# A change to a kernel

A Trainium2 kernel in raw Bass. Each change is traced through the code before it is run; then its result is given, and at the end why.

## The inputs

From the reference program:

~~~python
D_MODEL = 1024
BATCH = 1
SEQ = 512
DEPTH = 2
D_MIX = D_MODEL
SSD_WIDTH = D_MIX // 2
SSD_HEADDIM = 64
SSD_HEADS = SSD_WIDTH // SSD_HEADDIM
SSD_GROUPS = 2
SSD_HEADS_PER_GROUP = SSD_HEADS // SSD_GROUPS
SSD_STATE = 128
SSD_XBC = SSD_WIDTH + 2 * SSD_GROUPS * SSD_STATE
CONV_WIDTH = 4
CHUNK = 128
ATTN_WIDTH = D_MIX - SSD_WIDTH
DIFF_HEAD_DIM = 64
DIFF_HEADS = ATTN_WIDTH // (2 * DIFF_HEAD_DIM)
DIFF_V_DIM = 2 * DIFF_HEAD_DIM
ATTN_QK = DIFF_HEADS * 2 * DIFF_HEAD_DIM
ATTN_V = DIFF_HEADS * DIFF_V_DIM
Q_BLOCK = 128
ROPE_THETA = 10000.0
D_FF = -(-(8 * D_MODEL) // (3 * 256)) * 256
IN_SPLITS = (SSD_WIDTH, SSD_XBC, SSD_HEADS, ATTN_QK, ATTN_QK, ATTN_V)
D_IN_PROJ = SSD_WIDTH + SSD_XBC + SSD_HEADS + 2 * ATTN_QK + ATTN_V
ALPHA = (2 * DEPTH) ** 0.25
BETA = (8 * DEPTH) ** -0.25
N_MOD = 6
EPS = 1e-5
kernel_name = 'hymba_ssd_diffattn_deepnorm_adaln'
_drawn_inputs = setup_inputs
def setup_inputs(seed: int = 0) -> dict:
    key = jax.random.key(seed)
    ks = jax.random.split(key, 22)
    f32 = jnp.float32
    L = DEPTH
    def nrm(k, shape, scale):
        return jax.random.normal(k, shape, f32) * scale
    x = nrm(ks[0], (BATCH, SEQ, D_MODEL), 1.0)
    c = nrm(ks[1], (BATCH, D_MODEL), 1.0)
    w_mod = nrm(ks[2], (L, D_MODEL, N_MOD * D_MODEL), 0.01)
    b_mod = nrm(ks[3], (L, N_MOD * D_MODEL), 0.01)
    w_in = nrm(ks[4], (L, D_MODEL, D_IN_PROJ), D_MODEL ** -0.5)
    conv_w = nrm(ks[5], (L, CONV_WIDTH, SSD_XBC), CONV_WIDTH ** -0.5)
    conv_b = nrm(ks[6], (L, SSD_XBC), 0.02)
    dt0 = jnp.exp(jax.random.uniform(ks[7], (L, SSD_HEADS), f32, math.log(1e-3), math.log(1e-1)))
    dt_bias = dt0 + jnp.log(-jnp.expm1(-dt0))
    a_log = jnp.log(jax.random.uniform(ks[8], (L, SSD_HEADS), f32, 1.0, 16.0))
    d_skip = 1.0 + nrm(ks[9], (L, SSD_HEADS), 0.02)
    ssd_norm_w = 1.0 + nrm(ks[10], (L, SSD_WIDTH), 0.02)
    lam_qk = nrm(ks[11], (L, 4, DIFF_HEAD_DIM), 0.1)
    attn_norm_w = 1.0 + nrm(ks[12], (L, DIFF_V_DIM), 0.02)
    w_out = nrm(ks[13], (L, D_MIX, D_MODEL), BETA * D_MIX ** -0.5)
    ln1_g = 1.0 + nrm(ks[14], (L, D_MODEL), 0.02)
    ln1_b = nrm(ks[15], (L, D_MODEL), 0.02)
    w_gate_up = nrm(ks[16], (L, D_MODEL, 2 * D_FF), D_MODEL ** -0.5)
    w_down = nrm(ks[17], (L, D_FF, D_MODEL), BETA * D_FF ** -0.5)
    ln2_g = 1.0 + nrm(ks[18], (L, D_MODEL), 0.02)
    ln2_b = nrm(ks[19], (L, D_MODEL), 0.02)
    return {'x': x, 'c': c, 'w_mod': w_mod, 'b_mod': b_mod, 'w_in': w_in,
            'conv_w': conv_w, 'conv_b': conv_b, 'dt_bias': dt_bias, 'a_log': a_log,
            'd_skip': d_skip, 'ssd_norm_w': ssd_norm_w, 'lam_qk': lam_qk,
            'attn_norm_w': attn_norm_w, 'w_out': w_out, 'ln1_g': ln1_g, 'ln1_b': ln1_b,
            'w_gate_up': w_gate_up, 'w_down': w_down, 'ln2_g': ln2_g, 'ln2_b': ln2_b}
def setup_inputs(seed=0):
    import zlib
    import numpy as np
    out = dict(_drawn_inputs(seed))
    spreads = {}
    factors = {'b_mod': 3.553, 'conv_b': 5.262, 'd_skip': 8.0, 'ssd_norm_w': 8.0, 'attn_norm_w': 8.0}
    for name, (base, spread) in spreads.items():
        noise = np.random.default_rng([zlib.crc32(name.encode()), seed]).standard_normal(out[name].shape)
        drawn = base * np.exp(spread * noise) if base else spread * noise
        out[name] = __import__('jax').numpy.asarray(drawn.astype(out[name].dtype))
    for name, factor in factors.items():
        out[name] = (out[name] * factor).astype(out[name].dtype)
    return out
~~~

## The kernel

This version passes the check below. Parts that the changes do not touch are left out, as marked.

~~~python
import math
from contextlib import ExitStack
import numpy as np
import concourse.bass as bass
from concourse import mybir
F32 = mybir.dt.float32
F32R = mybir.dt.float32r
BF16 = mybir.dt.bfloat16
ALU = mybir.AluOpType
ACT = mybir.ActivationFunctionType
AXX = mybir.AxisListType.X
P = 128
LAYERS = 2
D = 1024
SEQ = 512
CH = SEQ // P
KD = D // P
HEADS = 8
HDIM = 64
AH = 4
D_FF = 2816
FT = D_FF // P
EPS = 1e-5
# ... lines 24 to 39 stand in the diff
NPAR = 145
def mod_block(i):
    if i < 10:
        return 0, i
    if i < 22:
# ... lines 45 to 69 stand in the diff
        base = nc.sbuf_base
        base += -base % 32
        used = [0]
        def place(name, shape, dt, at=None):
            size = int(np.prod(shape[1:])) * (2 if dt == BF16 else 4)
            off = used[0] if at is None else at
            if at is None:
                used[0] += size + (-size) % 32
            return nc.alloc_sbuf_tensor_at(name, shape, dt, offset=base + off)
        KB = 1024
        xr = place("residual", [P, KD, SEQ], F32)
        h_hi = place("h_hi", [P, KD, SEQ], F32R)
        h_lo = place("h_lo", [P, KD, SEQ], F32R)
        F0 = used[0]
        used[0] += 88 * KB
        T0 = used[0]
# ... lines 86 to 88 left out
        conv_in = place("conv_in", [P, 8, SEQ + 3], F32, F0)
# ... lines 90 to 92 left out
        xsF = place("xsF", [P, 4, SEQ], F32, F0 + 32 * KB)
        zs = place("zs", [P, CH, SEQ], F32, F0 + 32 * KB)
        yt = place("y_tok", [P, CH, SEQ], F32, F0 + 40 * KB)
        bcF = place("bcF", [P, 4, SEQ], F32, F0 + 48 * KB)
        xs_tok = place("xs_tok", [P, CH, SEQ], F32, F0 + 56 * KB)
        y_hi = place("y_hi", [P, KD, SEQ], F32R, F0 + 48 * KB)
# ... lines 99 to 104 left out
        y_lo = place("y_lo", [P, KD, SEQ], F32R, F0 + 64 * KB)
# ... lines 106 to 110 left out
        s1 = place("s1", [P, SEQ], F32, T0)
        s2 = place("s2", [P, SEQ], F32, T0 + 2 * KB)
# ... lines 113 to 119 stand in the diff
        lamt = place("lamt", [P, LAYERS, 4, 64], F32, T0)
        lamp = place("lamp", [P, LAYERS, 2, 64], F32, T0 + 2 * KB)
# ... lines 122 to 126 left out
        ident, tri, maskf, ones = (cst[:, i * P:(i + 1) * P] for i in range(4))
# ... lines 128 to 130 left out
        prm = place("params", [P, LAYERS, NPAR], F32)
        modc = place("modc", [P, LAYERS, 48], F32)
# ... lines 133 to 135 left out
        wdt_hi = place("wdt_hi", [P, KD, HEADS], F32R)
        wdt_lo = place("wdt_lo", [P, KD, HEADS], F32R)
# ... lines 138 to 145 left out
        vecs = place("ln_vecs", [P, 6, KD], F32)
        (VGP, VS, VG, VB, VAG, VAB) = range(6)
        assert base + used[0] <= nc.sbuf_usable_end, (used[0], nc.sbuf_usable_end - base)
        ps = ctx.enter_context(nc.psum_tensor("ps", [P, 8, SEQ], F32))
        def sem(name):
            return ctx.enter_context(nc.semaphore(name))
# ... lines 152 to 161 left out
        bank_done = sem("bank_done")
# ... lines 163 to 170 left out
        mod_col = sem("mod_col")
        vec_ready = sem("vec_ready")
        h_hi_ready = sem("h_hi_ready")
        h_ready = sem("h_ready")
        xa_ready = sem("xa_ready")
        wdt_hi_ready = sem("wdt_hi_ready")
        wdt_ready = sem("wdt_ready")
        conv_raw = sem("conv_raw")
        pads_ready = sem("pads_ready")
        conv_lin = sem("conv_lin")
# ... lines 181 to 187 stand in the diff
        a_ready = sem("a_ready")
# ... lines 189 to 201 left out
        rope_done = sem("rope_done")
        pad_half = sem("pad_half")
        kpad_ready = sem("kpad_ready")
        v_ready = sem("v_ready")
        z_tanh = sem("z_tanh")
        z_ready = sem("z_ready")
        gated = sem("gated")
# ... lines 209 to 213 left out
        ys_hi = sem("ys_hi")
        ys_ready = sem("ys_ready")
# ... lines 216 to 230 left out
        ln_r = sem("ln_r")
# ... lines 232 to 248 left out
        def wait_loaded(eng, r, it=0, step=0):
            eng.wait_ge(raw_loaded[r % RING], 16 * (r // RING + 1) + (16 * step // RING) * it)
        def wait_used(eng, s, it=0):
            if s < 0:
                return
            l, u = divmod(s, UNITS)
            g, j, n = group_of(u)
# ... lines 256 to 262 stand in the diff
        block = ctx.enter_context(nc.Block())
        @block.sync
# ... lines 265 to 275 stand in the diff
                    sp.wait_ge(slab_split, r - RING + 1 + step * it)
# ... lines 277 to 286 left out
            def load_mod(r, lb, j, it=0, step=0, blk=0):
                room(r, it, step)
                src = w_mod[lb, 2 * j * P:2 * (j + 1) * P, :].rearrange("(k p) n -> p k n", p=P)
                sp.dma_start(raw[:, r % RING, :, :], src[:, :, bass.ds(blk * SEQ, SEQ)])\
                  .then_inc(raw_loaded[r % RING], 16)
            for r in range(4 * MOD_FRONT):
                load_mod(r, 0, r % 4, blk=r // 4)
            for l in range(LAYERS):
                if l:
                    sp.wait_ge(bank_done, 4 * NG * l)
                sp.dma_start(cosT[:, :], rope[0]).then_inc(rope_loaded, 16)
                sp.dma_start(sinT[:, :], rope[1]).then_inc(rope_loaded, 16)
# ... lines 299 to 307 stand in the diff
                with sp.Fori(0, MLP_G) as g:
# ... lines 309 to 323 left out
        def _(pe):
            def slab(l, u, act_hi, act_lo, ready, weights_move=False, bank_free=None, it=0):
                s = UNITS * l + u
                g, j, n = group_of(u)
                step = raw_step(l)
# ... lines 329 to 338 stand in the diff
                            trio = [(act_hi[:, k, cols], w_hi[:, c, kk, :]), (act_hi[:, k, cols], w_lo[:, c, kk, :]),
                                    (act_lo[:, k, cols], w_hi[:, c, kk, :])]
                        else:
# ... lines 342 to 350 stand in the diff
                    mmi.then_inc(slab_used, 1)
            def mod_reduce(i, it=0):
# ... lines 353 to 359 stand in the diff
                for j in range(4):
                    last = pe.matmul(ps[:, mod_bank(i), j:j + 1], macc[:, j * P:(j + 1) * P], ones[:, 0:1],
                                     start=True, stop=True)
# ... lines 363 to 375 stand in the diff
                pe.matmul(ps[:, 7, 64:96], ones, dts[:, DAA, :], start=True, stop=True).then_inc(cs_mm, 1)
            def ssd_first(l, c):
# ... lines 378 to 399 left out
            def ssd_second(l, c):
# ... lines 401 to 411 left out
                for g in range(2):
                    gd = slice(g * 256, (g + 1) * 256)
                    last = pe.matmul(ps[:, 6, gd], b_tok[:, c, g * P:(g + 1) * P], xdec[:, gd], start=True, stop=True)
# ... lines 415 to 423 stand in the diff
                n = (i + 1) * P
# ... lines 425 to 454 left out
            def step(l, t):
                if t < 16:
                    qk(l, t)
                if 1 <= t <= 16:
                    turn_w(l, t - 1)
                if 2 <= t <= 17:
                    pv(l, t - 2)
                if t >= 7 and t % 4 == 3:
                    i = (t - 7) // 4
                    pe.wait_ge(wt_ready, 16 * l + min(t, 16))
                    turn_o(l, i)
                    pe.wait_ge(yo_hi, CH * l + i + 1)
                    pe.wait_ge(yo_ready, CH * l + i + 1)
# ... lines 468 to 481 stand in the diff
                for i, src in enumerate((s1, s2)):
                    for c in range(CH):
                        last = pe.matmul(ps[:, 4, 4 * i + c:4 * i + c + 1], src[:, c * P:(c + 1) * P], meancol[:, :],
                                         start=True, stop=True)
                last.then_inc(ln_stats, 1)
            def ln_spread(n):
# ... lines 488 to 498 stand in the diff
            for l in range(LAYERS):
# ... lines 500 to 508 left out
                frees = {
                    1: lambda m: pe.wait_ge(conv_raw, 8 * l + m + 1),
                    2: lambda m: pe.wait_ge(conv_raw, 8 * l + 4 + m + 1),
# ... lines 512 to 540 stand in the diff
                    pe.wait_ge(h_ready, 8 * e + k + 1)
                def mlp_group(g, first):
                    def free(m):
                        sm = mlp_a if m < 2 else mlp_f
                        pe.wait_ge(sm, FT * l + m % 2 + 1 + 2 * (g - 1))
# ... lines 546 to 566 left out
        def _(act):
            chained = [0]
            def chain(ins):
                chained[0] += 1
                ins.then_inc(act_chain, 1)
                act.wait_ge(act_chain, chained[0])
# ... lines 573 to 580 left out
            def affine(e, k):
# ... lines 582 to 591 left out
                act.activation(h32[:, k % 2, :], xr[:, k, :], ACT.Identity, bias=vecs[:, VB, k:k + 1],
                               scale=vecs[:, VG, k:k + 1]).then_inc(h32_ready, 1)
                act.wait_ge(h32_ready, 8 * e + k + 1)
# ... lines 595 to 601 stand in the diff
                    act.wait_ge(conv_out, 8 * l + t - 1)
                src = xsF[:, t, :] if t < 4 else bcF[:, t - 4, :]
                act.activation(conv_th[:, t % 2, :], src, ACT.Tanh).then_inc(conv_tanh, 1)
            def qk_evac(l, t):
                act.wait_ge(bank_done, 4 * (NG * l + 2 + t // 4) + t % 4 + 1)
                dst = q[:, t, :] if t < 4 else kpad[:, 0, t - 4, :]
                act.activation(dst, ps[:, t % 4, :], ACT.Copy).then_inc(qk_raw, 1)
            def ssd_act(l, c):
                act.wait_ge(ssd_p1, CH * l + c + 1)
                act.activation(xs_tok[:, c, :], ps[:, 6, :], ACT.Copy)
                act.activation(b_tok[:, c, :], ps[:, 7, 256:512], ACT.Copy).then_inc(tok_copied, 1)
                if c:
                    act.wait_ge(m_ready, CH * l + c)
                for hh in range(HEADS):
                    col = c * HEADS + hh
                    last = act.activation(lm[:, hh, :], ps[:, 4 + hh // 4, (hh % 4) * P:(hh % 4 + 1) * P], ACT.Exp,
                                          bias=dts[:, DN, col:col + 1])
                last.then_inc(l_ready, 1)
# ... lines 620 to 651 left out
            def step(l, t):
                if 1 <= t <= 16:
                    wt_copy(l, t - 1)
                if t < 16:
                    exps(l, t)
                if t >= 5 and t % 4 == 1:
                    o_squares(l, (t - 5) // 4)
                if t >= 6 and t % 4 == 2:
                    i = (t - 6) // 4
                    root(att_v, CH * l + i + 1, att_y0, 4)
                if t >= 7 and t % 4 == 3:
                    yo_high(l, (t - 7) // 4)
            def squares(n, m):
                act.wait_ge(ln_r, 8 * n + m + 1)
                if m >= 2:
                    act.wait_ge(ln_s2, 7 * n + max(m - 2, 1))
                act.activation(sq[:, m % 2, :], xr[:, m, :], ACT.Square).then_inc(ln_sq, 1)
            def ln_head(n):
# ... lines 670 to 676 stand in the diff
                    act.activation(f_hi[:, bass.ds(2 * it + j, 1), :], h32[:, j:j + 1, :], ACT.Copy).then_inc(f_hi_ready, 1)
            act.dma_start(cvec, ccol).then_inc(c_loaded, 16)
            act.dma_start(cst[:, :], consts).then_inc(small_loaded, 16)
            act.dma_start(prm[:, :, :], par).then_inc(small_loaded, 16)
# ... lines 681 to 695 left out
            for l in range(LAYERS):
                for u in range(U_MLP):
# ... lines 698 to 703 left out
                    if u == 20:
# ... lines 705 to 711 stand in the diff
                        act.preload_act_table_set("natural_log_exp_and_others")
# ... lines 713 to 716 left out
                    if u == 0:
# ... lines 718 to 723 stand in the diff
# ... lines 724 to 728 left out
                    if u == 7:
                        act.wait_ge(cs_ready, l + 1)
# ... lines 731 to 757 stand in the diff
# ... lines 758 to 791 left out
        def _(pool):
            def rotate(l, t):
                src = q[:, t, :] if t < 4 else kpad[:, 0, t - 4, :]
                pool.wait_ge(qk_raw, 8 * l + t + 1)
                if t >= 2:
                    pool.wait_ge(rope_done, 8 * l + t - 1)
                for b in range(4):
                    o = b ^ 1
                    pool.dma_start(rot[32 * b:32 * b + 32, t % 2, :], src[32 * o:32 * o + 32, :])\
                        .then_inc(rot_dma[t % 2], 16)
            def pad(l, h):
                pool.wait_ge(rope_done, 8 * l + 4 + h + 1)
                pool.memset(kpad[64:128, 0, h, :], 0.0).then_inc(pad_half, 1)
                pool.wait_ge(pad_half, AH * l + h + 1)
                pool.memset(kpad[0:64, 1, h, :], 0.0).then_inc(kpad_ready, 1)
                pool.wait_ge(kpad_ready, AH * l + h + 1)
# ... lines 808 to 821 left out
            def next_residual(e, k):
# ... lines 823 to 825 left out
                else:
                    pool.tensor_scalar(xr[:, k, :], xr[:, k, :], vecs[:, VAG, k:k + 1], vecs[:, VAB, k:k + 1],
                                       ALU.mult, ALU.add).then_inc(xa_ready, 1)
            for k in range(KD):
                next_residual(0, k)
# ... lines 831 to 848 stand in the diff
# ... lines 849 to 855 left out
        def _(dve):
            chained = [0]
            def chain(ins, loop=0):
                chained[0] += 1
                ins.then_inc(dve_chain, 1)
                dve.wait_ge(dve_chain, chained[0] + loop)
            def split(l, u, it=0):
# ... lines 863 to 865 left out
                r = raw_of(l, u)
# ... lines 867 to 878 stand in the diff
                wait_loaded(dve, r, it, step)
# ... lines 880 to 887 left out
                dve.scalar_tensor_tensor(macc[:, :], raw[:, r % RING, 1, :], cvec[:, 2 * j + 1:2 * j + 2], macc[:, :],
                                         ALU.mult, ALU.add).then_inc(slab_split, 1)
            def mod_bias(i, it=0):
                lb, blk = mod_block(i)
                dve.wait_ge(mod_mm, i + 1 + it)
                dst = modc[:, lb, bass.ds(4 * it + 4 * blk, 4)]
# ... lines 894 to 916 stand in the diff
                    l = n // 2
                    dve.wait_ge(mod_col, 24)
                    gate = m[:, l, 40:48]
# ... lines 920 to 928 stand in the diff
                dve.tensor_scalar(vecs[:, VAG, :], g, ALPHA, None, ALU.mult)
                dve.tensor_scalar(vecs[:, VAB, :], b, ALPHA, None, ALU.mult)
                dve.tensor_tensor(vecs[:, VG, :], g, vecs[:, VS, :], ALU.mult)
                chain(dve.tensor_tensor(vecs[:, VB, :], b, vecs[:, VS, :], ALU.mult))
# ... lines 933 to 941 stand in the diff
                if m == 1:
                    dve.tensor_tensor(s1[:, :], xr[:, 0, :], xr[:, 1, :], ALU.add).then_inc(ln_s1, 1)
# ... lines 944 to 949 stand in the diff
                chain(dve.tensor_tensor(a, a, v0, ALU.mult))
# ... lines 951 to 976 left out
            def conv(l, t):
                dve.wait_ge(conv_raw, 8 * l + t + 1)
                if t == 0:
# ... lines 980 to 987 stand in the diff
                        chain(ins)
                ins.then_inc(conv_lin, 1)
            def conv_end(l, t):
                dve.wait_ge(conv_tanh, 8 * l + t + 1)
# ... lines 992 to 998 stand in the diff
# ... lines 999 to 1023 left out
            def ssd_mid(l, c):
                cs = slice(c * HEADS, (c + 1) * HEADS)
                if c == 0:
                    dve.wait_ge(cs_exp, l + 1)
                    chain(dve.tensor_tensor(dts[:, DDEC, :], dts[:, DDEC, :], dts[:, DT, :], ALU.mult))
                dve.wait_ge(tok_copied, CH * l + c + 1)
                dve.tensor_tensor(heads(xdt[:, :]), heads(xs_tok[:, c, :]), per_head(dts[:, DT, cs]), ALU.mult)
                dve.tensor_tensor(heads(xdec[:, :]), heads(xs_tok[:, c, :]), per_head(dts[:, DDEC, cs]), ALU.mult)\
                   .then_inc(xd_ready, 1)
                dve.wait_ge(l_ready, CH * l + c + 1)
                for g in range(2):
                    cb = ps[:, 7, g * P:(g + 1) * P].unsqueeze(1).to_broadcast([P, 4, P])
                    last = dve.tensor_tensor(mm[:, 4 * g:4 * g + 4, :], lm[:, 4 * g:4 * g + 4, :], cb, ALU.mult)
                last.then_inc(m_ready, 1)
# ... lines 1038 to 1100 left out
            def step(l, t):
                if 1 <= t <= 16:
                    combine(l, t - 1)
                if t < 16:
                    biggest(l, t)
                if t >= 5 and t % 4 == 1:
                    o_out(l, (t - 5) // 4)
                if t >= 6 and t % 4 == 2:
                    o_scale(l, (t - 6) // 4)
                if t >= 7 and t % 4 == 3:
                    yo_low(l, (t - 7) // 4)
            def mlp_end(l, it):
                for j in range(2):
# ... lines 1114 to 1120 stand in the diff
                for j in range(2):
                    dve.wait_ge(f_hi_ready, FT * l + j + 1 + 2 * it)
# ... lines 1123 to 1159 left out
            h_low(0, 1)
# ... lines 1161 to 1178 stand in the diff
                        else:
# ... lines 1180 to 1191 left out
                    if 5 <= u <= 12:
# ... lines 1193 to 1212 stand in the diff
                        newton(8)
                        dve.wait_ge(ssdw_loaded, 16 * (l + 1))
                        for c in range(CH):
                            for g in range(2):
                                gd = slice(g * 256, (g + 1) * 256)
                                last = dve.scalar_tensor_tensor(yt[:, c, gd], yt[:, c, gd],
# ... lines 1219 to 1235 stand in the diff
                if l == 0:
# ... lines 1237 to 1343 left out
~~~

## The check

Each version is built for the chip and then run in the instruction-level simulator with its race detector on. The run must end, and the outputs must be finite and agree with the reference within bounds. A version can fail by a data race, a semaphore race, a deadlock, NaN or inf, wrong values, a read of memory that it has not written, or a refusal by the build. The simulator fills memory that was never written with NaN and refuses most reads of bytes that still belong to an earlier tile.

## Change 1, to the kernel above

~~~diff
--- before.py
+++ after.py
@@ -24,16 +24,19 @@
 ALPHA = (2 * LAYERS) ** 0.25
 NEG = -1.0e30
 RING = 4
-GROUPS = ["xs", "bc", "q", "k", "v", "z", "out0", "out1"] + [f"mlp{g}" for g in range(FT // 2)] + ["down0", "down1"]
+GROUPS = ["xs", "bc", "q", "k", "v", "z", "out_s0", "out_s1", "out_a0", "out_a1"] + \
+    [f"mlp{g}" for g in range(FT // 2)] + ["down0", "down1"]
 NG = len(GROUPS)
+G_OUT, G_MLP = GROUPS.index("out_s0"), GROUPS.index("mlp0")
 MLP_G = FT // 2
 U_MLP = 32
+U_OUT = 24
 U_DOWN = U_MLP + 4 * MLP_G
 DOWN_SLABS = FT // 2
 UNITS = U_DOWN + 2 * DOWN_SLABS
 MOD_BLOCKS = 12
 MOD_FRONT = 4
-MOD_A_UNITS = 12
+MOD_A = [2] * 4 + [1] * 8 + [0] * 17 + [2, 2, 4]
 MOD_DOWN = 12
 C_BMOD, C_LN1G, C_LN1B, C_LN2G, C_LN2B = 0, 48, 56, 64, 72
 C_CONVW, C_CONVB, C_ATTNW, C_DTB, C_ALOG, C_DSKIP = 80, 112, 120, 121, 129, 137
@@ -45,25 +48,44 @@
         return 1, i - 10
     return 0, i - 12
 def mod_bank(i):
-    return 6 if i < 10 else 7
+    return 6 if i < 8 else 7
 def raw_of(l, u):
     if u >= UNITS:
         return raw_of(l + 1, u - UNITS)
     if l == 0:
         front = 4 * MOD_FRONT
-        if u < MOD_A_UNITS:
-            return front + 3 * u
         if u < U_MLP:
-            return front + 2 * MOD_A_UNITS + u
+            return front + u + sum(MOD_A[:u])
         i = u - U_MLP
-        at = front + 2 * MOD_A_UNITS + U_MLP
+        at = front + sum(MOD_A) + U_MLP
         both = 4 * MLP_G + MOD_DOWN
         return at + 2 * i if i < both else at + both + i
     return raw_of(0, UNITS - 1) + 1 + u
+def mod_behind(u):
+    first = sum(MOD_A[:u])
+    n = MOD_A[u] if u < len(MOD_A) else 0
+    return [(MOD_FRONT + m // 4, m % 4, raw_of(0, u) + 1 + m - first) for m in range(first, first + n)]
+MOD_LAST = {i: (u, r) for u in range(len(MOD_A)) for i, j, r in mod_behind(u) if j == 3}
 def group_of(u):
+    if u < U_OUT:
+        return u // 4, u % 4, 4
+    if u < U_MLP:
+        return G_OUT + (u - U_OUT) // 2, (u - U_OUT) % 2, 2
     if u < U_DOWN:
-        return u // 4, u % 4, 4
+        return G_MLP + (u - U_MLP) // 4, u % 4, 4
     return NG - 2 + (u - U_DOWN) // DOWN_SLABS, (u - U_DOWN) % DOWN_SLABS, DOWN_SLABS
+BETWEEN = {8: [("dt", 0)]}
+for c in range(CH):
+    BETWEEN[26 + 3 * c] = [("first", c)]
+    BETWEEN[28 + 3 * c] = [("second", c)]
+AHEAD_OF_OUT = 10
+for t in range(AH * CH + 4):
+    at = 38 + t if t < AHEAD_OF_OUT else 2 * U_OUT + t - AHEAD_OF_OUT - 1
+    if t != AHEAD_OF_OUT:
+        BETWEEN.setdefault(min(at, 2 * (U_OUT + 4) - 1), []).append(("step", t))
+ROPE_AT = {13: [0, 1], 14: [2], 15: [3], 16: [4], 17: [5], 18: [6], 19: [7]}
+def between(u):
+    return BETWEEN.get(2 * u, []) + BETWEEN.get(2 * u + 1, [])
 def kernel_body(nc, xT, ccol, w_mod, w_in, w_out, w_gu, w_down, par, ssdw, lamqk, wdt, consts, rope, outT):
     ctx = ExitStack()
     with ctx:
@@ -113,7 +135,8 @@
         sq = place("sq", [P, 2, SEQ], F32, T0 + 4 * KB)
         diag = place("diag", [P, 2, CH, P], F32, T0 + 4 * KB)
         h32 = place("h32", [P, 2, SEQ], F32, T0 + 8 * KB)
-        rot = place("rot", [P, 2, SEQ], F32, T0)
+        dtF = place("dt_feature", [P, SEQ], F32, T0)
+        rot = place("rot", [P, 2, SEQ], F32, F0 + 80 * KB)
         state = place("state", [P, SEQ], F32, T0 + 4 * KB)
         prob = place("prob", [P, 2, 2, SEQ], F32, T0)
         wT = place("wT", [P, 2, CH, P], F32, T0 + 8 * KB)
@@ -181,7 +204,10 @@
         conv_tanh = sem("conv_tanh")
         conv_out = sem("conv_out")
         dt_mm = sem("dt_mm")
+        dt_copied = sem("dt_copied")
+        dt_turned = sem("dt_turned")
         dt_abs = sem("dt_abs")
+        out_half = sem("out_half")
         dt_exp = sem("dt_exp")
         dt_w = sem("dt_w")
         dt_ln = sem("dt_ln")
@@ -256,7 +282,7 @@
             if j == n - 1:
                 eng.wait_ge(bank_done, 4 * (NG * l + g + 1) + 4 * it)
             else:
-                before = (UNITS - NG) * l + (3 * g if u < U_DOWN else 3 * (NG - 2) + (n - 1) * (g - NG + 2))
+                before = (UNITS - NG) * l + u - j - g
                 eng.wait_ge(slab_used, before + j + 1 + 3 * it)
         def raw_step(l):
             return 8 if l == 0 else 4
@@ -265,11 +291,14 @@
         def _(sp):
             def w_src(l, u, it=0):
                 g, j, _ = group_of(u)
+                if g in (G_OUT + 2, G_OUT + 3):
+                    j += 2
                 rows = slice(2 * j * P, 2 * (j + 1) * P)
-                if u < 24:
+                if u < U_OUT:
                     return w_in[l, rows, g * SEQ:(g + 1) * SEQ].rearrange("(k p) n -> p k n", p=P)
                 if u < U_MLP:
-                    return w_out[l, rows, (g - 6) * SEQ:(g - 5) * SEQ].rearrange("(k p) n -> p k n", p=P)
+                    half = (g - G_OUT) % 2
+                    return w_out[l, rows, half * SEQ:(half + 1) * SEQ].rearrange("(k p) n -> p k n", p=P)
                 return w_down[l, rows, (g - NG + 2) * SEQ:(g - NG + 3) * SEQ].rearrange("(k p) n -> p k n", p=P)
             def room(r, it=0, step=0):
                 if r >= RING:
@@ -299,9 +328,9 @@
                 sp.dma_start(wdt_raw[:, :, :], wdt[l]).then_inc(wdt_loaded, 16)
                 for u in range(U_MLP):
                     load_w(l, u)
-                    if l == 0 and u < MOD_A_UNITS:
-                        for i in (2 * u, 2 * u + 1):
-                            load_mod(raw_of(0, u) + 1 + i % 2, 0, i % 4, blk=MOD_FRONT + i // 4)
+                    if l == 0:
+                        for i, j, r in mod_behind(u):
+                            load_mod(r, 0, j, blk=i)
                     if u == 24:
                         sp.wait_ge(rope_done, 8 * (l + 1))
                         sp.dma_start(ssdw_row[:, :], ssdw[l]).then_inc(ssdw_loaded, 16)
@@ -329,10 +358,11 @@
                 pe.wait_ge(slab_split, raw_of(l, u) + 1 + step * it)
                 c = s % RING
                 for kk in range(2):
-                    k = 2 * j + kk
+                    kg = 2 * j + kk
+                    k = kg + (4 if g in (G_OUT + 2, G_OUT + 3) else 0)
                     ready(k)
                     for m in range(4):
-                        if k == 0 and bank_free:
+                        if kg == 0 and bank_free:
                             bank_free(m)
                         cols = slice(m * P, (m + 1) * P)
                         if weights_move:
@@ -342,9 +372,9 @@
                             trio = [(w_hi[:, c, kk, cols], act_hi[:, k, :]), (w_hi[:, c, kk, cols], act_lo[:, k, :]),
                                     (w_lo[:, c, kk, cols], act_hi[:, k, :])]
                         for i, (stat, mov) in enumerate(trio):
-                            mmi = pe.matmul(ps[:, m, :], stat, mov, start=(k == 0 and i == 0),
-                                            stop=(k == 2 * n - 1 and i == 2))
-                        if k == 2 * n - 1:
+                            mmi = pe.matmul(ps[:, m, :], stat, mov, start=(kg == 0 and i == 0),
+                                            stop=(kg == 2 * n - 1 and i == 2))
+                        if kg == 2 * n - 1:
                             mmi.then_inc(bank_done, 1)
                     yield_after(l, u, kk)
                 if j < n - 1:
@@ -353,7 +383,7 @@
                 if i < MOD_FRONT:
                     r = 4 * i + 3
                 elif i < 10:
-                    r = raw_of(0, 2 * (i - MOD_FRONT) + 1) + 2
+                    r = MOD_LAST[i][1]
                 else:
                     r = raw_of(0, U_MLP + 4 * (i - 10) + 3) + 1
                 pe.wait_ge(slab_split, r + 1 + 8 * it)
@@ -363,13 +393,17 @@
                 last.then_inc(mod_mm, 1)
             def dt_project(l):
                 pe.wait_ge(wdt_ready, l + 1)
+                for k in range(KD):
+                    for i, (w, a) in enumerate([(wdt_hi, h_hi), (wdt_lo, h_hi), (wdt_hi, h_lo)]):
+                        last = pe.matmul(ps[0:HEADS, 7, :], w[:, k, :], a[:, k, :], start=(k == 0 and i == 0),
+                                         stop=(k == KD - 1 and i == 2))
+                last.then_inc(dt_mm, 1)
+            def dt_turn(l, _):
+                pe.wait_ge(dt_copied, l + 1)
                 for c in range(CH):
-                    for k in range(KD):
-                        tok = slice(c * P, (c + 1) * P)
-                        for i, (a, w) in enumerate([(h_hi, wdt_hi), (h_hi, wdt_lo), (h_lo, wdt_hi)]):
-                            last = pe.matmul(ps[:, 7, c * HEADS:(c + 1) * HEADS], a[:, k, tok], w[:, k, :],
-                                             start=(k == 0 and i == 0), stop=(k == KD - 1 and i == 2))
-                last.then_inc(dt_mm, 1)
+                    last = pe.transpose(ps[:, 7, c * HEADS:(c + 1) * HEADS], dtF[0:HEADS, c * P:(c + 1) * P],
+                                        ident[0:HEADS, 0:HEADS])
+                last.then_inc(dt_turned, 1)
             def cumsum(l):
                 pe.wait_ge(a_ready, l + 1)
                 pe.matmul(ps[:, 7, 32:64], tri, dts[:, DAA, :], start=True, stop=True)
@@ -415,9 +449,10 @@
                 last.then_inc(ssd_p2, 1)
             def qk(l, t):
                 i, h = divmod(t, AH)
+                if t < AH:
+                    pe.wait_ge(rope_done, 8 * l + AH + h + 1)
+                    pe.wait_ge(kpad_ready, AH * l + h + 1)
                 if t == 0:
-                    pe.wait_ge(rope_done, 8 * (l + 1))
-                    pe.wait_ge(kpad_ready, AH * (l + 1))
                     pe.wait_ge(ssd_d2, CH * (l + 1))
                 else:
                     pe.wait_ge(exp_done, 16 * l + t)
@@ -468,14 +503,9 @@
             def turn_ys(l):
                 for c in range(CH):
                     pe.wait_ge(ys_scaled, CH * l + c + 1)
-                    if c:
-                        pe.wait_ge(ys_hi, CH * l + c)
-                        pe.wait_ge(ys_ready, CH * l + c)
                     for j in range(4):
-                        last = pe.transpose(ps[:, 6, j * P:(j + 1) * P], yt[:, c, j * P:(j + 1) * P], ident)
+                        last = pe.transpose(ps[:, c, j * P:(j + 1) * P], yt[:, c, j * P:(j + 1) * P], ident)
                     last.then_inc(trs_mm, 1)
-                pe.wait_ge(ys_hi, CH * (l + 1))
-                pe.wait_ge(ys_ready, CH * (l + 1))
             def ln_sums(n):
                 pe.wait_ge(ln_s1, 7 * (n + 1))
                 pe.wait_ge(ln_s2, 7 * (n + 1))
@@ -488,11 +518,9 @@
                 for i in range(2):
                     pe.wait_ge(ln_diag, 2 * n + i + 1)
                     pe.matmul(ps[:, 5 + i, :], ones, diag[:, i, :, :], start=True, stop=True).then_inc(ln_rows, 1)
-            STEPS = {(21, 1): [0], (22, 0): [1], (22, 1): [2], (23, 0): [3], (23, 1): [4],
-                     (24, 0): [8], (24, 1): [9], (25, 0): [10], (25, 1): [11, 12, 13, 14, 15, 16, 17, 18, 19]}
             def yield_after(l, u, kk):
-                for t in STEPS.get((u, kk), []):
-                    step(l, t)
+                for what, t in BETWEEN.get(2 * u + kk, []):
+                    {"dt": dt_turn, "first": ssd_first, "second": ssd_second, "step": step}[what](l, t)
             pe.wait_ge(consts_ready, 1)
             for i in range(MOD_FRONT):
                 mod_reduce(i)
@@ -512,29 +540,28 @@
                     3: lambda m: pe.wait_ge(qk_raw, 8 * l + m + 1),
                     4: lambda m: pe.wait_ge(qk_raw, 8 * l + 4 + m + 1),
                     5: lambda m: pe.wait_ge(v_ready, CH * l + m + 1),
-                    6: lambda m: pe.wait_ge(z_ready, CH * l + m + 1),
-                    7: lambda m: pe.wait_ge(ln_r, 16 * l + m + 1),
+                    7: lambda m: pe.wait_ge(out_half, 8 * l + m + 1),
+                    8: lambda m: pe.wait_ge(out_half, 8 * l + 4 + m + 1),
+                    9: lambda m: pe.wait_ge(ln_r, 16 * l + m + 1),
                 }
                 for u in range(U_MLP):
-                    g = u // 4
-                    if l == 0 and u < 10 and u % 2 == 1 or (l == 0 and u == 0):
-                        mod_reduce(MOD_FRONT + (u + 1) // 2)
-                    if u == 24:
-                        for t in (5, 6, 7):
-                            step(l, t)
+                    g = group_of(u)[0]
+                    if l == 0:
+                        for i in MOD_LAST:
+                            if max(MOD_LAST[i][0] - 2, 0) == u:
+                                mod_reduce(i)
+                    if u == U_OUT:
+                        step(l, AHEAD_OF_OUT)
                         turn_ys(l)
-                    if u < 24:
+                    if u < U_OUT:
                         slab(l, u, h_hi, h_lo, h_tile if g == 0 else none, weights_move=GROUPS[g] in "vz",
                              bank_free=frees.get(g))
                     else:
-                        slab(l, u, y_hi, y_lo, y_tile, bank_free=frees[g])
+                        slab(l, u, y_hi, y_lo, y_tile, bank_free=frees.get(g))
                     if u == 3:
                         dt_project(l)
                     if u == 6:
                         cumsum(l)
-                    if 13 <= u <= 20:
-                        c = (u - 13) // 2
-                        (ssd_first if (u - 13) % 2 == 0 else ssd_second)(l, c)
                 ln_sums(2 * l)
                 ln_spread(2 * l)
                 def h2_tile(k, e=2 * l + 1):
@@ -595,7 +622,12 @@
                 act.activation(h_hi[:, k, :], h32[:, k % 2, :], ACT.Copy).then_inc(h_hi_ready, 1)
             def conv_evac(l, t):
                 act.wait_ge(bank_done, 4 * (NG * l + t // 4) + t % 4 + 1)
-                act.activation(conv_in[:, t, 3:SEQ + 3], ps[:, t % 4, :], ACT.Copy).then_inc(conv_raw, 1)
+                act.activation(conv_in[:, t, 3:SEQ + 3], ps[:, t % 4, :], ACT.Copy)
+                if t == 0:
+                    act.wait_ge(vec_ready, 1)
+                dst = xsF[:, t, :] if t < 4 else bcF[:, t - 4, :]
+                act.activation(dst, ps[:, t % 4, :], ACT.Identity, bias=prm[:, l, C_CONVB + t:C_CONVB + t + 1],
+                               scale=prm[:, l, C_CONVW + 4 * t + 3:C_CONVW + 4 * t + 4]).then_inc(conv_raw, 1)
             def conv_tanhs(l, t):
                 act.wait_ge(conv_lin, 8 * l + t + 1)
                 if t >= 2:
@@ -670,7 +702,7 @@
                 root(ln_v, n + 1, ln_y0, 4)
             def mlp_evac(l, it, last=False):
                 for j in range(2):
-                    act.wait_ge(bank_done, 4 * (NG * l + 8) + j + 1 + 4 * it)
+                    act.wait_ge(bank_done, 4 * (NG * l + G_MLP) + j + 1 + 4 * it)
                     act.activation(sq[:, j, :], ps[:, j, :], ACT.Tanh, scale=0.5).then_inc(mlp_th, 1)
                 for j in range(2):
                     act.wait_ge(mlp_f, FT * l + j + 1 + 2 * it)
@@ -705,7 +737,10 @@
                         for c in range(CH):
                             act.wait_ge(bank_done, 4 * (NG * l + 4) + c + 1)
                             act.activation(v[:, c, :], ps[:, c, :], ACT.Copy).then_inc(v_ready, 1)
-                    if u == 24:
+                    if u == 19:
+                        act.preload_act_table_set("natural_log_exp_and_others")
+                    if u == U_OUT:
+                        act.preload_act_table_set("exp_and_others")
                         for c in range(CH):
                             act.wait_ge(bank_done, 4 * (NG * l + 5) + c + 1)
                             act.activation(zs[:, c, :], ps[:, c, :], ACT.Tanh, scale=0.5).then_inc(z_tanh, 1)
@@ -718,6 +753,8 @@
                         act.wait_ge(wdt_loaded, 16 * (l + 1))
                         act.activation(wdt_hi[:, :, :], wdt_raw[:, :, :], ACT.Copy).then_inc(wdt_hi_ready, 1)
                     if u == 4:
+                        act.wait_ge(dt_mm, l + 1)
+                        act.activation(dtF[0:HEADS, :], ps[0:HEADS, 7, :], ACT.Copy).then_inc(dt_copied, 1)
                         act.preload_act_table_set("natural_log_exp_and_others")
                         act.wait_ge(dt_abs, l + 1)
                         act.activation(dts[:, DE, :], dts[:, DA, :], ACT.Exp, scale=-1.0).then_inc(dt_exp, 1)
@@ -731,27 +768,25 @@
                         act.activation(dts[:, DEA, :], dts[:, DCS, :], ACT.Exp)
                         act.activation(dts[:, DDEC, :], dts[:, DDEC, :], ACT.Exp)
                         act.activation(dts[:, DTOT, :], ps[:, 7, 64:96], ACT.Exp).then_inc(cs_exp, 1)
-                    if 14 <= u <= 20 and u % 2 == 0:
-                        ssd_act(l, (u - 14) // 2)
-                    for t in {21: [0], 22: [1, 2], 23: [3, 4], 24: [5]}.get(u, []):
-                        step(l, t)
-                    if u == 24:
+                    if u == U_OUT:
                         for c in range(CH):
                             act.wait_ge(gated, CH * l + c + 1)
                             for g in range(2):
                                 last = act.activation(zs[:, c, g * 256:(g + 1) * 256], yt[:, c, g * 256:(g + 1) * 256], ACT.Square,
                                                       accum_out=nrm[:, 5, 2 * c + g:2 * c + g + 1])
                             last.then_inc(gate_sq, 1)
-                        step(l, 6)
+                        step(l, AHEAD_OF_OUT)
                         root(ssd_v, l + 1, ssd_y0, 8)
-                        step(l, 7)
                         for c in range(CH):
                             act.wait_ge(trs_mm, CH * l + c + 1)
-                            act.activation(y_hi[:, 0:4, c * P:(c + 1) * P], ps[:, 6, :].rearrange("p (h t) -> p h t", h=4),
+                            act.activation(y_hi[:, 0:4, c * P:(c + 1) * P], ps[:, c, :].rearrange("p (h t) -> p h t", h=4),
                                            ACT.Copy).then_inc(ys_hi, 1)
-                    for t in {24: [8, 9], 25: [10, 11, 12, 13, 14, 15, 16, 17, 18, 19]}.get(u, []):
-                        step(l, t)
-                    if u == 28:
+                    for what, t in between(u):
+                        if what == "first":
+                            ssd_act(l, t)
+                        elif what == "step":
+                            step(l, t)
+                    if u == 30:
                         for m in range(4):
                             squares(2 * l, m)
                 hi(l, U_MLP + 3)
@@ -831,18 +866,20 @@
             for l in range(LAYERS):
                 pool.wait_ge(h_ready, 8 * (2 * l + 1))
                 pool.memset(conv_in[:, :, 0:3], 0.0).then_inc(pads_ready, 1)
-                for t in range(4):
+                for t in range(3):
                     rotate(l, t)
                 skip_term(l, 0)
+                rotate(l, 3)
                 skip_term(l, 1)
-                for t in range(4, 8):
-                    rotate(l, t)
-                    if t >= 6:
-                        pad(l, t - 6)
+                rotate(l, 4)
+                rotate(l, 5)
                 skip_term(l, 2)
-                pad(l, 2)
+                rotate(l, 6)
+                pad(l, 0)
                 skip_term(l, 3)
-                pad(l, 3)
+                rotate(l, 7)
+                for h in range(1, AH):
+                    pad(l, h)
                 for m in range(8):
                     sum_squares(2 * l, m)
                 for k in range(KD):
@@ -867,12 +904,11 @@
                 dve.wait_ge(hi_ready, s + 1 + 4 * it)
                 dve.tensor_tensor(w_lo[:, s % RING, :, :], raw[:, r % RING, :, :], w_hi[:, s % RING, :, :].bitcast(F32),
                                   ALU.subtract).then_inc(slab_split, 1)
-            def fold_mod(i, j, it=0, loop=0):
+            def fold_mod(i, j, it=0, loop=0, at=0):
                 if i < MOD_FRONT:
                     r = 4 * i + j
                 elif i < 10:
-                    m = 4 * (i - MOD_FRONT) + j
-                    r = raw_of(0, m // 2) + 1 + m % 2
+                    r = at
                 else:
                     r = raw_of(0, U_MLP + 4 * (i - 10) + j) + 1
                 step = 8
@@ -894,23 +930,23 @@
                 bias = prm[:, lb, bass.ds(4 * it + 4 * blk, 4)]
                 dve.tensor_tensor(dst, ps[:, mod_bank(i), 0:4], bias, ALU.add).then_inc(mod_col, 1)
             def mod_in_a(u):
-                if u >= MOD_A_UNITS:
-                    return
-                for m in (2 * u, 2 * u + 1):
-                    i, j = MOD_FRONT + m // 4, m % 4
-                    fold_mod(i, j)
-                    if j == 1 and i > MOD_FRONT:
+                for i, j, r in mod_behind(u):
+                    fold_mod(i, j, at=r)
+                    if j == 1 and i not in (MOD_FRONT, 8):
                         mod_bias(i - 1)
             def h_low(e, k):
                 dve.wait_ge(h_hi_ready, 8 * e + k + 1)
                 dve.tensor_tensor(h_lo[:, k, :], h32[:, k % 2, :], h_hi[:, k, :].bitcast(F32), ALU.subtract)\
                    .then_inc(h_ready, 1)
+            def gate_vector(n, gate):
+                if n:
+                    dve.wait_ge(xa_ready, 8 * (n + 1))
+                chain(dve.tensor_scalar(vecs[:, VGP, :], gate, 1.0, None, ALU.add))
             def vectors(e):
                 n = e - 1
                 m = modc
                 if n % 2 == 0:
                     l = n // 2
-                    dve.wait_ge(mod_col, 10)
                     gate, sc, sh = m[:, l, 16:24], m[:, l, 32:40], m[:, l, 24:32]
                     g, b = prm[:, l, C_LN1G:C_LN1G + KD], prm[:, l, C_LN1B:C_LN1B + KD]
                 else:
@@ -920,9 +956,10 @@
                     g, b = prm[:, l, C_LN2G:C_LN2G + KD], prm[:, l, C_LN2B:C_LN2B + KD]
                     if l + 1 < LAYERS:
                         sc, sh = m[:, l + 1, 8:16], m[:, l + 1, 0:8]
-                if n:
-                    dve.wait_ge(xa_ready, 8 * e)
-                chain(dve.tensor_scalar(vecs[:, VGP, :], gate, 1.0, None, ALU.add))
+                if n % 2:
+                    gate_vector(n, gate)
+                else:
+                    dve.wait_ge(mod_col, 10)
                 if n == 2 * LAYERS - 1:
                     return
                 chain(dve.tensor_scalar(vecs[:, VS, :], sc, 1.0, None, ALU.add))
@@ -933,9 +970,11 @@
                 dve.tensor_tensor(vecs[:, VB, :], vecs[:, VB, :], sh, ALU.add).then_inc(vec_ready, 1)
             def residual(n, m):
                 l, w = divmod(n, 2)
-                g = NG * l + (6 if w == 0 else NG - 2) + m // 4
+                g = NG * l + (G_OUT + 2 if w == 0 else NG - 2) + m // 4
                 dve.wait_ge(xa_ready, 8 * n + m + 1)
                 dve.wait_ge(bank_done, 4 * g + m % 4 + 1)
+                if w == 0 and m == 0:
+                    dve.wait_ge(out_half, 8 * (l + 1))
                 dve.scalar_tensor_tensor(xr[:, m, :], ps[:, m % 4, :], vecs[:, VGP, m:m + 1], xr[:, m, :], ALU.mult, ALU.add)\
                    .then_inc(ln_r, 1)
                 dve.wait_ge(ln_r, 8 * n + m + 1)
@@ -944,6 +983,11 @@
                 elif m > 1:
                     dve.wait_ge(ln_s1, 7 * n + m - 1)
                     dve.tensor_tensor(s1[:, :], s1[:, :], xr[:, m, :], ALU.add).then_inc(ln_s1, 1)
+            def residual_ssd(l, m):
+                dve.wait_ge(xa_ready, 16 * l + m + 1)
+                dve.wait_ge(bank_done, 4 * (NG * l + G_OUT + m // 4) + m % 4 + 1)
+                dve.scalar_tensor_tensor(xr[:, m, :], ps[:, m % 4, :], vecs[:, VGP, m:m + 1], xr[:, m, :], ALU.mult, ALU.add)\
+                   .then_inc(out_half, 1)
             def newton(w):
                 v0, y0, a = nrm[:, 0, 0:w], nrm[:, 2, 0:w], nrm[:, 3, 0:w]
                 chain(dve.tensor_tensor(a, y0, y0, ALU.mult))
@@ -980,8 +1024,6 @@
                     dve.wait_ge(pads_ready, l + 1)
                 dst = xsF[:, t, :] if t < 4 else bcF[:, t - 4, :]
                 w = prm[:, l, C_CONVW + 4 * t:C_CONVW + 4 * t + 4]
-                chain(dve.tensor_scalar(dst, conv_in[:, t, 3:SEQ + 3], w[:, 3:4], prm[:, l, C_CONVB + t:C_CONVB + t + 1],
-                                        ALU.mult, ALU.add))
                 for i in (2, 1, 0):
                     ins = dve.scalar_tensor_tensor(dst, conv_in[:, t, i:i + SEQ], w[:, i:i + 1], dst, ALU.mult, ALU.add)
                     if i:
@@ -992,7 +1034,7 @@
                 dst = xsF[:, t, :] if t < 4 else bcF[:, t - 4, :]
                 dve.scalar_tensor_tensor(dst, conv_th[:, t % 2, :], 1.0, dst, ALU.add, ALU.mult).then_inc(conv_out, 1)
             def dt_first(l):
-                dve.wait_ge(dt_mm, l + 1)
+                dve.wait_ge(dt_turned, l + 1)
                 bias = prm[:, l, C_DTB:C_DTB + HEADS].unsqueeze(1).to_broadcast([P, CH, HEADS])
                 chain(dve.tensor_tensor(dts[:, DU, :].rearrange("p (c h) -> p c h", c=CH),
                                         ps[:, 7, 0:32].rearrange("p (c h) -> p c h", c=CH), bias, ALU.add))
@@ -1114,7 +1156,7 @@
                     dve.wait_ge(mlp_th, FT * l + j + 1 + 2 * it)
                     dve.scalar_tensor_tensor(sq[:, j, :], sq[:, j, :], 1.0, ps[:, j, :], ALU.add, ALU.mult).then_inc(mlp_a, 1)
                 for j in range(2):
-                    dve.wait_ge(bank_done, 4 * (NG * l + 8) + 2 + j + 1 + 4 * it)
+                    dve.wait_ge(bank_done, 4 * (NG * l + G_MLP) + 2 + j + 1 + 4 * it)
                     dve.wait_ge(mlp_a, FT * l + j + 1 + 2 * it)
                     dve.scalar_tensor_tensor(h32[:, j, :], sq[:, j, :], 0.5, ps[:, 2 + j, :], ALU.mult, ALU.mult)\
                        .then_inc(mlp_f, 1)
@@ -1161,18 +1203,22 @@
             for l in range(LAYERS):
                 e = 2 * l
                 for u in range(U_MLP):
-                    if u == 24:
+                    if u == U_OUT:
                         for c in range(CH):
                             dve.wait_ge(z_tanh, CH * l + c + 1)
                             dve.scalar_tensor_tensor(zs[:, c, :], zs[:, c, :], 1.0, ps[:, c, :], ALU.add, ALU.mult)\
                                .then_inc(z_ready, 1)
+                            dve.wait_ge(z_ready, CH * l + c + 1)
+                            dve.scalar_tensor_tensor(yt[:, c, :], yt[:, c, :], 0.5, zs[:, c, :], ALU.mult, ALU.mult)\
+                               .then_inc(gated, 1)
                     split(l, u + 3)
                     if l == 0:
                         mod_in_a(u + 3)
                         if u + 3 >= U_MLP:
                             fold_mod(10, u + 3 - U_MLP)
-                    if u == 8 and l == 0:
-                        mod_bias(9)
+                    for i in (7, 9):
+                        if u == MOD_LAST[i][0] - 1 and l == 0:
+                            mod_bias(i)
                     if u < 3:
                         if l:
                             ln_tiles(2 * l - 1, [2 * u + 2, 2 * u + 3])
@@ -1193,20 +1239,8 @@
                         conv_end(l, u - 5)
                     if u == 7:
                         sums(l)
-                    if 14 <= u <= 20 and u % 2 == 0:
-                        ssd_mid(l, (u - 14) // 2)
-                    if 15 <= u <= 21 and u % 2 == 1:
-                        ssd_end(l, (u - 15) // 2)
-                    if 13 <= u <= 20:
-                        rope_tile(l, u - 13)
-                    for t in {21: [0], 22: [1, 2], 23: [3, 4], 24: [5]}.get(u, []):
-                        step(l, t)
-                    if u == 24:
-                        for c in range(CH):
-                            dve.wait_ge(z_ready, CH * l + c + 1)
-                            dve.scalar_tensor_tensor(yt[:, c, :], yt[:, c, :], 0.5, zs[:, c, :], ALU.mult, ALU.mult)\
-                               .then_inc(gated, 1)
-                        step(l, 6)
+                    if u == U_OUT:
+                        step(l, AHEAD_OF_OUT)
                         dve.wait_ge(gate_sq, CH * (l + 1))
                         dve.tensor_scalar(nrm[:, 0, :], nrm[:, 5, :], 1.0 / 256, EPS, ALU.mult, ALU.add).then_inc(ssd_v, 1)
                         dve.wait_ge(ssd_y0, l + 1)
@@ -1219,17 +1253,33 @@
                                                                 nrm[:, 3, 2 * c + g:2 * c + g + 1],
                                                                 ssdw_row[:, gd], ALU.mult, ALU.mult)
                             last.then_inc(ys_scaled, 1)
-                        step(l, 7)
                         for c in range(CH):
                             tok = slice(c * P, (c + 1) * P)
                             dve.wait_ge(ys_hi, CH * l + c + 1)
-                            dve.tensor_tensor(y_lo[:, 0:4, tok], ps[:, 6, :].rearrange("p (h t) -> p h t", h=4),
+                            dve.tensor_tensor(y_lo[:, 0:4, tok], ps[:, c, :].rearrange("p (h t) -> p h t", h=4),
                                               y_hi[:, 0:4, tok].bitcast(F32), ALU.subtract).then_inc(ys_ready, 1)
-                    for t in {24: [8, 9], 25: [10, 11, 12, 13, 14, 15, 16, 17, 18, 19]}.get(u, []):
-                        step(l, t)
+                    for what, t in between(u):
+                        if what == "first":
+                            ssd_mid(l, t)
+                        elif what == "second":
+                            ssd_end(l, t)
+                        elif what == "step":
+                            step(l, t)
+                    for t in ROPE_AT.get(u, []):
+                        rope_tile(l, t)
+                    if u == 23:
+                        if l == 0:
+                            dve.wait_ge(mod_col, 6)
+                        gate_vector(2 * l, modc[:, l, 16:24])
+                    if u == 31:
+                        vectors(2 * l + 1)
                     if u == 26:
-                        vectors(2 * l + 1)
+                        for m in range(4):
+                            residual_ssd(l, m)
                     if u == 28:
+                        for m in range(4, 8):
+                            residual_ssd(l, m)
+                    if u == 30:
                         for m in range(4):
                             residual(2 * l, m)
                 split(l, U_MLP + 3)
~~~

### Trace

1. Hunks in order.
   - Groups and tables: 22 slots of `GROUPS` become "out_s0", "out_s1", "out_a0", "out_a1" plus the rest. New `U_OUT`, `MOD_A`, `MOD_LAST`, `BETWEEN`, `ROPE_AT`. `mod_bank` now switches to bank 7 at i = 8.
   - Placement: new `dtF` at T0; `rot` moves to F0 + 80 KB.
   - Semaphores: `dt_copied`, `dt_turned`, `out_half`. `wait_used` gets a new `before`.
   - SP: source rows for the four out groups; mod loads follow `mod_behind`.
   - PE: `slab` uses `kg` and `k`; `mod_reduce` takes r from `MOD_LAST`; dt is projected feature-major into ps[0:8, 7, :] and turned back; `qk` waits per head; `turn_ys` uses banks 0 to 3 and drops its `ys_hi`/`ys_ready` waits; `yield_after` reads `BETWEEN`; `frees` gets entries 7, 8, 9.
   - ACT: `conv_evac` also writes the last conv tap; table loads, a dt copy, steps by `between(u)`, squares at u = 30.
   - Pool: a new order of rotate, skip and pad.
   - DVE: `fold_mod(at=)`, `gate_vector`, `residual_ssd`, shorter `conv`, gating at the top of u = 24, steps by `between(u)`.

2. Mod tables. `MOD_A` has 4 + 8 + 17 + 3 = 32 entries and sums to 24 = 6 blocks of 4. Last slabs: i = 4 at u = 1, 5 at 3, 6 at 7, 7 at 11, 8 at 30, 9 at 31. PE reduces them at u = 0, 1, 5, 9, 28, 29. DVE folds unit u + 3 during u, so block 7 is folded at DVE u = 8 before PE u = 9 needs it, and block 9 at DVE u = 28 before PE u = 29. `mod_bias(8)` falls at m = 21, DVE u = 28, and PE issues `mod_reduce(8)` ahead of slab 28. `vectors` waits `mod_col` 10 at u = 31, and `mod_bias(9)` runs at u = 30. These counts agree.

3. `wait_used`. `before = (UNITS - NG) * l + u - j - g` counts non-final slabs before the group. At u = 24, j = 0, g = 6 it is 18 = 6 × 3. At u = 26 it is 26 − 0 − 7 = 19, which is 18 + 1. Right. At u = 32, g = 10, it is 22 = 18 + 4. Right.

4. Is dt's new round trip free of a cycle? PE projects after slab 3; ACT waits `dt_mm` and copies to `dtF`; PE waits `dt_copied` after slab 4, kk = 0; DVE waits `dt_turned`. Slab 4, kk = 0 itself waits `conv_raw` up to 8l + 4, so ACT must evacuate those banks before its `dt_abs` wait. The call of `conv_evac` is left out, so its place is not settled here. The transpose takes SBUF [8, 128] with an 8 × 8 identity into PSUM, and both operands start at partition 0, which is legal.

5. `conv_evac` writes conv_in and then xsF or bcF, with `conv_raw` on the second instruction. DVE waits `conv_raw` and then updates dst in three taps, with `chain` between them. The removed `tensor_scalar` is replaced by that ACT write with bias C_CONVB + t and scale from column 3 of the same four, so the arithmetic is equal.

6. Rope against early steps. Step 0 is slot 38 and step 1 slot 39, both in slab 19. `qk(0)` needs `rope_done` 8l + 5 and `kpad_ready` 1; `qk(1)` needs 8l + 6 and 2. DVE does tile 4 at u = 16 and tile 5 at u = 17. Pool reaches pad(1) after rotate(7), which needs only `rope_done` 8l + 6. Tile 7 at u = 19 follows DVE steps 0 and 1, and neither needs it. Step 2 is slot 40, after slab 20's `v_ready` waits, so pv(0) has its v. No cycle here. What else lies at F0 + 80 KB is in left-out lines.

7. `turn_ys` now writes banks 0 to 3 and slab 24 overwrites them with group 6 absent from `frees`. The order then rests on `y_tile`, which is left out. Whether it waits `ys_ready` cannot be read, so this remains an open risk and not a finding.

8. Steps inside the SSD half of the output projection. For t = 11 to 19 the slot is 48 + (t − 11), capped at 55: t = 11 → 48, 13 → 50, 15 → 52, 16 → 53, 17 → 54, 18 and 19 → 55. `yield_after` runs slot 2u + kk after the matmuls of that kk. So slab 26 runs step 15 after kk = 0 and step 16 after kk = 1.

9. What does slab 26 need to start? `group_of(26)` gives G_OUT + 1 = 7, j = 0, so kg = 0 at kk = 0. `if kg == 0 and bank_free: bank_free(m)` calls `7: lambda m: pe.wait_ge(out_half, 8 * l + m + 1)`. For l = 0, m = 0, PE waits for `out_half` ≥ 1 before its first matmul of slab 26, hence before step 15.

10. Who raises `out_half`? Only `residual_ssd`, on DVE. For m = 0 to 3 it is called under `if u == 26:`. In that iteration's text order, DVE does `split(l, u + 3)`, then `for what, t in between(u)`, then the rope, u == 23 and u == 31 items, and only then `residual_ssd(l, 0..3)`. between(26) is slots 52 and 53: step(15), step(16).

11. Can DVE pass step(15) while PE has not issued its own? DVE step(15) calls combine(14), biggest(15) and, as 15 % 4 == 3, yo_low(2). Their bodies are left out. PE step(15) is the place of `qk(l, 15)`, whose scores biggest(15) must read, and of `turn_o(l, 2)`, whose result yo_low(2) must read. PE also waits `yo_ready` ≥ CH * l + 3 after that `turn_o`, so that increment is due from this step. DVE step(16) likewise wants the product of step 15. DVE's queue is strict FIFO by the Trainium skill's PSUM page, so `residual_ssd` cannot overtake the blocked wait.

12. The cycle in layer 0: PE waits `out_half` ≥ 1 at slab 26, kk = 0. DVE waits for scores 15, which PE issues only after that kk. No other engine raises `out_half`. Slab 24, group 6, has no such wait, so PE does arrive here. Compare u = 28: between(28) is empty, so `residual_ssd(4..7)` there is not blocked, and u = 30 is likewise free.

13. The remaining places. `residual` waits `out_half` 8(l + 1) before adding the attention half. `mod_reduce(8)` writes bank 7 after PE has passed `yo_ready` of step 19, which covers attention reads there. Squares and `residual` at u = 30 have no steps beside them.

14. Weighing. The open points, `y_tile` and the memory at F0 + 80 KB, are only possible. The PE and DVE cycle at slab 26 holds on every schedule and needs only that a DVE step reads what the PE step of the same number produces. The forecast is that the run stops in layer 0 with PE on `out_half` and DVE in step 15.

Verdict before the run: it deadlocks (chance of passing: 4 in 100).

### Result

The version deadlocked.

~~~text
DeadlockException: Deadlock detected!
simulate(): machine quiescent with 47 timeline(s) still parked — deadlock:
  core 0 I-1693: parked on SemWait { wait: SyncWait { sync_type: semaphore, id: 138, ant_name: Some("out_half"), wait_mode: sem_ge_imm, wait_value: Some(1), wait_reg: None }, receive_overhead_ns: 29 }
  core 0 I-251: parked on SemWait
~~~

## Trying a fix

Steps 9 to 12 found this fault. I-1693, parked on `out_half` for 1, is PE's `bank_free(0)` in slab 26 of layer 0; the line for I-251 is cut before its semaphore. A repair must put `residual_ssd(l, 0..3)` ahead of DVE step 15.

~~~diff
--- before.py
+++ after.py
@@ -1259,4 +1259,7 @@
                             dve.tensor_tensor(y_lo[:, 0:4, tok], ps[:, c, :].rearrange("p (h t) -> p h t", h=4),
                                               y_hi[:, 0:4, tok].bitcast(F32), ALU.subtract).then_inc(ys_ready, 1)
+                    if u == 26:
+                        for m in range(4):
+                            residual_ssd(l, m)
                     for what, t in between(u):
                         if what == "first":
@@ -1274,7 +1277,4 @@
                     if u == 31:
                         vectors(2 * l + 1)
-                    if u == 26:
-                        for m in range(4):
-                            residual_ssd(l, m)
                     if u == 28:
                         for m in range(4, 8):
~~~

`residual_ssd(l, 0..3)` needs `bank_done` from slab 25, which PE raises before its step 14, and `gate_vector` ran at u = 23. So `out_half` reaches 4 before DVE blocks in step 15, and slab 26 can start. No count changes, and u = 28 has no steps beside it. The main risk is a fault hidden behind this stop: `y_tile`, reuse of memory in layer 1, or the late mod blocks. These are only possible, so a pass is more likely than not. Chance of passing: 72 in 100.

The patched version passed the check.

The run confirms the order: with `residual_ssd(l, 0..3)` ahead of DVE's steps 15 and 16, both layers end with values within bounds; the patched version was not run on a chip. The patch cures the fault. It gives up only the place of steps 15 and 16 ahead of these four calls. That DVE blocks in step 15 rests, as step 11 does, on the left-out bodies of `combine`, `biggest` and `yo_low`. At u = 26 the moved calls pass only `step(l, 15)` and `step(l, 16)`, so the pass shows that one of these two held DVE. The "must" in the try is too strict: putting steps 15 and 16 ahead of slab 26 on every engine would also break this cycle, which no run here tests.

## Why change 1 failed

A wait for a count can end only if what raises it does not stand, on an in-order queue, behind work that needs the waiting engine's later instructions. The Trainium skill's PSUM page gives the FIFO queue.

Before the change, `STEPS` ended in slab 25, while `ln_r` gated group 7 at slab 28 and `residual(2 * l, m)` ran at u = 28, so no step stood between. A chip should hang too, if DVE's step 15 waits as step 11 reads it.

The trace in hindsight. The forecast of a deadlock with a wait on `out_half` was right, and steps 9 to 12 decided it; the cut message does not show where DVE stood.

Step 1 is false: "22 slots of `GROUPS`". The list goes from 8 + 11 + 2 = 21 entries to 10 + 11 + 2 = 23. Nothing later used that number. Step 6 is too narrow where it says that `rotate(7)` "needs only `rope_done` 8l + 6": `rotate` also waits `qk_raw` ≥ 8l + 8, and `skip_term(l, 3)`, whose body is left out, stands ahead of it on Pool. The run that passed shows no cycle there.

The slots of step 8 recount correctly. Steps 4, 6 and 7 left `conv_evac`'s call, the bytes at F0 + 80 KB and `y_tile` open. The patched version keeps all three unchanged, and the simulator accepts them.

To carry over. When an increment that another engine waits for, such as a bank release, is placed among interleaved work, check that nothing ahead of it on its in-order queue needs, directly or through a further engine, what the waiting engine issues after its wait.
